# A change to a kernel

A Trainium2 kernel in raw Bass. Each change is traced through the code before it is run; then its result is given, and at the end why.

## The inputs

From the reference program:

~~~python
D_MODEL = 1024
BATCH = 1
SEQ = 1024
DEPTH = 1
DEC_BATCH = 8
DEC_SEQ = 1
PAST_LEN = 2048
PAGE_SIZE = 128
MLA_HEADS = 8
MLA_Q_RANK = 256
MLA_KV_RANK = 128
MLA_NOPE_DIM = 64
MLA_ROPE_DIM = 32
MLA_V_DIM = 64
MLA_LATENT = MLA_KV_RANK + MLA_ROPE_DIM
DIL_PATTERNS = ((128, 1), (512, 4), (2048, 16))
DIL_GROUP_HEADS = 4
DIL_HEADS = DIL_GROUP_HEADS * len(DIL_PATTERNS)
DIL_HEAD_DIM = 64
D_FF = 2816
ROPE_THETA = 10000.0
RMS_EPS = 1e-6
Q_BLOCK = 128
N_BRANCHES = 2
IN_SPLITS = (MLA_Q_RANK, MLA_KV_RANK, MLA_ROPE_DIM,
             DIL_HEADS * DIL_HEAD_DIM, DIL_HEADS * DIL_HEAD_DIM, DIL_HEADS * DIL_HEAD_DIM,
             N_BRANCHES * D_MODEL)
IN_COLS = sum(IN_SPLITS)
kernel_name = "mla_dilated_gated_macaron_step"
~~~

The reference program's inputs, by name, type and shape:

~~~text
x_prompt: float32 [1, 1024, 1024]
x_sample: float32 [8, 1, 1024]
cache_mla: float32 [1, 160, 128, 160]
cache_win0: float32 [1, 8, 128, 2, 4, 64]
cache_win1: float32 [1, 8, 512, 2, 4, 64]
cache_win2: float32 [1, 8, 2048, 2, 4, 64]
page_table: int32 [8, 16]
norm_ffn1: float32 [1, 1024]
ffn1_w_gate: float32 [1, 1024, 2816]
ffn1_w_up: float32 [1, 1024, 2816]
ffn1_w_down: float32 [1, 2816, 1024]
norm_mix: float32 [1, 1024]
w_in: float32 [1, 1024, 4768]
b_gate: float32 [1, 2048]
mla_q_norm: float32 [1, 256]
mla_kv_norm: float32 [1, 128]
mla_w_uq: float32 [1, 256, 768]
mla_w_uk: float32 [1, 128, 8, 64]
mla_w_uv: float32 [1, 128, 8, 64]
w_o_mla: float32 [1, 512, 1024]
w_o_dil: float32 [1, 256, 1024]
w_out: float32 [1, 1024, 1024]
norm_ffn2: float32 [1, 1024]
ffn2_w_gate: float32 [1, 1024, 2816]
ffn2_w_up: float32 [1, 1024, 2816]
ffn2_w_down: float32 [1, 2816, 1024]
norm_final: float32 [1024]
~~~

## The kernel

This version passes the check below. Parts that the changes do not touch are left out, as marked.

~~~python
from contextlib import ExitStack
import numpy as np
import concourse.bass as bass
from concourse import mybir
F32 = mybir.dt.float32
F32R = mybir.dt.float32r
BF16 = mybir.dt.bfloat16
U16 = mybir.dt.uint16
I32 = mybir.dt.int32
ALU = mybir.AluOpType
ACT = mybir.ActivationFunctionType
AX = mybir.AxisListType.X
P = 128
D = 1024
KD = D // P
SEQ = 1024
NS = 8
TOK = SEQ + NS
PAST = 2048
TILES = [(0, 352), (352, 352), (704, 328)]
NT = len(TILES)
TW = 352
DFF = 2816
NF = DFF // P
NPAIR = NF // 2
# ... lines 26 to 33 left out
NPG = PAST // P
LAT = 160
MSCALE = float(96 ** -0.5)
DSCALE = float(HD ** -0.5)
U_FFN = 3 * NF
U_PROJ = U_FFN
N_CHUNK = 16
U_V = U_PROJ + N_CHUNK
U_GATE = U_V + 6
U_MIX = U_GATE + 16
# ... lines 44 to 46 left out
RING = 4
RAW = 2
UW = 1024
PW = 768
G_NORM = [0, 8, 16, 24]
G_Q, G_KV, G_BIAS = 32, 34, 35
N_GAIN = 51
# ... lines 54 to 59 left out
NREC = 8
class Tally:
    def __init__(self, sem):
        self.sem, self.k = sem, 0
    def by(self, instruction):
        instruction.then_inc(self.sem, 1)
        self.k += 1
        return self.k
def build(nc, io):
    with ExitStack() as ctx:
        def sem(name):
            return ctx.enter_context(nc.semaphore(name))
        def sb(name, shape, dt=F32):
            return ctx.enter_context(nc.sbuf_tensor(name, shape, dt))
        rope_m = sb("rope_m", [P, TOK])
        gains = sb("gains", [P, N_GAIN])
        ident = sb("ident", [P, P])
        ones = sb("ones", [P, P])
# ... lines 78 to 80 left out
        eps = sb("eps", [P, 1])
# ... lines 82 to 97 left out
        def at(offset, name, shape, dt=F32):
            n = 4
            for s in shape[1:]:
                n *= s
            assert offset % 32 == 0 and offset + n <= ARENA, (name, offset, n)
            return nc.alloc_sbuf_tensor_at(name, shape, dt, offset=base + offset)
        x = at(123872, "x", [P, KD, TOK])
        raw = at(156896, "raw", [P, RAW, UW])
        w_hi = at(165088, "w_hi", [P, RING, UW], F32R)
        w_lo = at(181472, "w_lo", [P, RING, UW], F32R)
        u_hi = at(0, "u_hi", [P, KD, TOK], F32R)
        u_lo = at(33024, "u_lo", [P, KD, TOK], F32R)
        h_hi = at(66048, "h_hi", [P, 2, 2, TOK], F32R)
        h_lo = at(82560, "h_lo", [P, 2, 2, TOK], F32R)
# ... lines 112 to 118 stand in the diff
        ckv = at(74304, "ckv", [P, TOK])
        kr = at(78432, "kr", [P, TOK])
        stage = at(82560, "stage", [P, 3, TOK])
        v_stage = at(94944, "v_stage", [P, 2, NG * 256])
        wv_hi = at(123872, "wv_hi", [P, 2, UW], F32R)
        wv_lo = at(132064, "wv_lo", [P, 2, UW], F32R)
# ... lines 125 to 130 stand in the diff
        cq_hi = at(131808, "cq_hi", [P, 2, TOK], F32R)
        cq_lo = at(140064, "cq_lo", [P, 2, TOK], F32R)
        ckv_hi = at(148320, "ckv_hi", [P, TOK], F32R)
# ... lines 134 to 192 left out
        ps = ctx.enter_context(nc.psum_tensor("ps", [P, 8, 512], F32))
        x_landed = [sem(f"x_landed{t}") for t in range(NT)]
        x_first_landed = sem("x_first_landed")
        norm_const_landed = sem("norm_const_landed")
# ... lines 197 to 200 left out
        w_hi_done = sem("w_hi_done")
        split_done = sem("split_done")
        unit_used = sem("unit_used")
        sq_done = sem("sq_done")
        acc_done = sem("acc_done")
        ss_ready = sem("ss_ready")
        std_done = sem("std_done")
        r_done = sem("r_done")
# ... lines 209 to 214 stand in the diff
        h_mul = sem("h_mul")
        h_hi_done = sem("h_hi_done")
        h_ready = sem("h_ready")
        down_ready = sem("down_ready")
        down_evac = sem("down_evac")
        proj_ready = sem("proj_ready")
        act_read = sem("act_read")
        dve_read = sem("dve_read")
        rope_mul = sem("rope_mul")
        rope_add = sem("rope_add")
        kr_step = sem("kr_step")
# ... lines 226 to 310 left out
        out_evac = sem("out_evac")
        y_stored = sem("y_stored")
        win_copied = sem("win_copied")
        def tile(t):
            return slice(TILES[t][0], TILES[t][0] + TILES[t][1])
        def sq_event(q, t, m):
            return 24 * q + (NT * m + t if q == 2 else KD * t + m)
        def acc_count(q, t, m):
            return 21 * q + (NT * (m - 1) + t + 1 if q == 2 else (KD - 1) * t + m)
        def sq_place(q, e):
            return (e % NT, e // NT) if q == 2 else (e // KD, e % KD)
        def add_square(eng, V, q, t, m):
            if m == 0:
                return
            e, w = sq_event(q, t, m), TILES[t][1]
            eng.wait_ge(sq_done, e + 1)
            if m == 1:
                if q != 2 and t > 0:
                    eng.wait_ge(acc_done, acc_count(q, t - 1, KD - 1))
# ... lines 330 to 342 stand in the diff
            return slice(first, first + (P - 1) * s + 1, s)
# ... lines 344 to 351 stand in the diff
        N_VST = [4 + 2 * NG, 4]
        def n_rope_add(e):
            return 4 * (e // 3) + e % 3 + 1 + (e % 3 == 2)
# ... lines 355 to 371 left out
        def filler(S):
            i, s = divmod(S, 16)
            j = None
            first = 4 if i == 0 else 0
# ... lines 376 to 403 left out
        def _(sp):
# ... lines 405 to 529 left out
            first = U_MIX + RAW + KD
# ... lines 531 to 542 left out
            for n in range(first + 4 * n_loop, N_UNIT):
                sp.wait_ge(split_done, n - RAW + 1)
# ... lines 545 to 553 left out
        def _(pool):
            def split_unit(n, s, landed, used, to=None):
                hi, lo = to or (w_hi[:, s], w_lo[:, s])
                pool.wait_ge(w_landed[s % RAW], landed)
                if used is not None:
                    pool.wait_ge(unit_used, used)
                nc.gpsimd.tensor_tensor(hi, raw[:, s % RAW], zero[:].to_broadcast([P, UW]),
                                        ALU.add).then_inc(w_hi_done, 1)
                pool.wait_ge(w_hi_done, n + 1)
                nc.gpsimd.tensor_tensor(lo, raw[:, s % RAW], hi.bitcast(F32), ALU.subtract).then_inc(split_done, 1)
            nc.gpsimd.memset(zero[:], 0.0).then_inc(cleared, 1)
# ... lines 565 to 577 stand in the diff
                        split_unit(RING * i + k, k, 32 * i + 16 * (k // RAW + 1), RING * i + k - RING + 1)
            def split_straight(first, end):
                for n in range(first, end):
                    split_unit(n, n % RING, 16 * (n // RAW + 1), n - RING + 1 if n >= RING else None)
# ... lines 582 to 593 stand in the diff
            for n in (U_V + 3, U_V + 4):
                split_unit(n, n % RING, 16 * (n // RAW + 1), None, (wv_hi[:, n - U_V - 3], wv_lo[:, n - U_V - 3]))
            n = U_V + 5
            split_unit(n, n % RING, 16 * (n // RAW + 1), U_V, (w_hi[:, V_SLOT[3]], w_lo[:, V_SLOT[3]]))
            split_units(U_GATE, U_MIX)
            assert U_GATE % RING == 0 and (U_V - 2) % RING == 0
            assert (U_PROJ + 2) % RING == 0 and U_MIX % RING == 0 and U_FFN2 % RING == 0
            for i in range(4):
# ... lines 602 to 604 left out
                nc.gpsimd.tensor_tensor(pw_hi[:], pw_raw[:], zero[:].to_broadcast([P, PW]),
                                        ALU.add).then_inc(pw_hi_done, 1)
                pool.wait_ge(pw_hi_done, i + 1)
                nc.gpsimd.tensor_tensor(pw_lo[:], pw_raw[:], pw_hi[:].bitcast(F32),
                                        ALU.subtract).then_inc(pw_split, 1)
            pool.wait_ge(pv_ready, 16)
            for b in range(NS):
                if b % 2 == 0:
                    pool.wait_ge(latn_landed[b // 2], 16 * 2 * NPG)
                nc.gpsimd.tensor_tensor(kr_nat[:, b].rearrange("p (n f) -> p n f", f=32),
                                        latn[:, latent_slot(b) * NPG:(latent_slot(b) + 1) * NPG, P:LAT],
                                        zero[:].unsqueeze(2).to_broadcast([P, NPG, 32]), ALU.add
                                        ).then_inc(kr_packed, 1)
            for b in range(NS):
                pool.wait_ge(kvd_landed[b], 64)
                if b >= 2:
                    pool.wait_ge(dd_v, b - 1)
# ... lines 622 to 628 stand in the diff
        @block.tensor
        def _(pe):
            mm = nc.tensor.matmul
            def mm3(out, wh, wl, xh, xl, start, stop):
                a = mm(out, wh, xh, start=start, stop=False)
                mm(out, wh, xl, start=False, stop=False)
                return a, mm(out, wl, xh, start=False, stop=stop)
# ... lines 636 to 660 stand in the diff
                    a, b = mm3(ps[:, 6 + j % 2, 0:TILES[t][1]], w_hi[:, s + c, m * P:(m + 1) * P],
                               w_lo[:, s + c, m * P:(m + 1) * P], h_hi[:, par, c, tile(t)],
                               h_lo[:, par, c, tile(t)], c == 0, c == 1)
                    if j == 0 and c == 0:
                        a.then_inc(unit_used, 2)
                b.then_inc(down_ready, 1)
            def down(p, par, n, s):
                pe.wait_ge(split_done, n + 2)
                pe.wait_ge(h_ready, 6 * p + 6)
# ... lines 670 to 672 left out
            def last_down(p, n, q):
                pe.wait_ge(split_done, n + 2)
                pe.wait_ge(h_ready, 6 * p + 6)
# ... lines 676 to 707 stand in the diff
                        if t == at_tile and k == 0:
# ... lines 709 to 719 stand in the diff
                    elif c - 2 == 3:
# ... lines 721 to 727 stand in the diff
                return a, mm(out, u_hi[:, k, cols], wl, start=False, stop=stop)
            for i in range(9):
                cols = slice(i * P, i * P + P) if i < 8 else slice(TOK - P, TOK)
                out01, out2 = ps[:, 6 + i % 2, :], ps[:, 4 + i % 2, 0:256]
                def both(k0, k1):
                    for k in range(k0, k1):
                        if i == 0 and k % 2 == 0:
                            pe.wait_ge(split_done, U_V + (k // 2 + 1 if k < 6 else 6))
# ... lines 736 to 740 left out
                def third():
                    if i == 0:
                        pe.wait_ge(split_done, U_V + 5)
# ... lines 744 to 789 left out
            for i in range(4):
                for k in range(4):
                    def free(t, k=k, i=i):
                        pe.wait_ge(act_read, 12 * i + (A0 + 3 * (k - 2) + t + 1))
                    chunk(4 * i + (U_GATE + k), k, 3 * (k % 2), free, 1)
            pe.wait_ge(c_ready, 3)
            def projection(j, bank):
# ... lines 797 to 799 left out
                if e < 2:
                    half = slice(512 * e, 512 * e + 512)
# ... lines 802 to 817 left out
            def scores(S):
# ... lines 819 to 826 left out
                for a in range(0, n + 1, 4):
                    w = min(4, n + 1 - a) * P
                    bank = 2 * (S % 2) + a // 4
# ... lines 830 to 1069 left out
            def gvalues(s):
# ... lines 1071 to 1082 left out
                for j in range(GH):
                    h = SLOT_HEAD[j]
                    for k in range(2 if two else 1):
                        kt = n - 1 + k if two else n
# ... lines 1087 to 1127 left out
            for m in range(KD):
# ... lines 1129 to 1131 left out
                for t in range(NT):
                    j = NT * m + t
                    bank = 2 * ((j + 2) % 3)
# ... lines 1135 to 1148 left out
            for m in range(KD):
                n = U_OUT + m
                s = n % RING
                pe.wait_ge(split_done, n + 1)
                for t in range(NT):
                    j = NT * m + t
                    if j >= 2:
                        pe.wait_ge(out_evac, j - 1)
                    for k in range(KD):
                        if m == 0:
                            pe.wait_ge(m_ready, NT * k + t + 1)
                        a, b = mm3(ps[:, 6 + j % 2, 0:TILES[t][1]], w_hi[:, s, k * P:(k + 1) * P],
                                   w_lo[:, s, k * P:(k + 1) * P], m_hi[:, k, tile(t)], m_lo[:, k, tile(t)],
                                   k == 0, k == KD - 1)
# ... lines 1163 to 1170 stand in the diff
        def _(act):
            A = nc.scalar.activation
            def square(q, t, m, have):
                have(t, m)
                e = sq_event(q, t, m)
                if e - 24 * q >= 4:
# ... lines 1177 to 1235 stand in the diff
                    w = TILES[t][1]
                    act.wait_ge(gate_ready, 3 * f + (t + 1))
                    if not (isinstance(f, int) and 3 * f + t < 2):
                        act.wait_ge(h_mul, 3 * f + (t - 1))
                    A(silu[:, b, 0:w], ps[:, t, 0:w], ACT.Silu).then_inc(silu_done, 1)
                    act.wait_ge(h_mul, 3 * f + (t + 1))
                    if t == 0 and c == 0 and not (isinstance(p, int) and p < 2):
                        act.wait_ge(down_ready, 24 * p - 23)
# ... lines 1244 to 1251 stand in the diff
                            hidden(4 * i + (f0 + 2 + 2 * half + c), c, 1 - half, 2 * i + (p0 + 1 + half))
            norm(0, lambda t, m: act.wait_ge(x_first_landed if t == 0 and m < KD // 2 else x_landed[t], 16))
            ffn(0)
            norm(1, lambda t, m: act.wait_ge(down_evac, 2 + 24 * NPAIR - 24 + KD * t + m + 1))
            def store_roped(c):
                g, w = divmod(c - 4, 4)
                act.wait_ge(rope_add, 4 * (c - 4) + 4)
# ... lines 1259 to 1286 stand in the diff
            def store_v(i):
                act.wait_ge(v_evac, i + 1)
                if i < 8:
                    act.dma_start(io["v_nat"][i * P:(i + 1) * P], v_stage[:, i % 2]).then_inc(v_stored[i % 2], 16)
                    return
                for g in range(NG):
                    src = v_stage[120:128, i % 2, g * 256:(g + 1) * 256]
                    act.dma_start(io["v_rows"].rearrange("(b h) (g e) -> b g h e", h=GH, g=NG)[:, g],
                                  src.rearrange("b (h e) -> b h e", h=GH)).then_inc(v_stored[i % 2], 16)
                    act.dma_start(win_out[g][:, GROUPS[g][0] - 1, 1].rearrange("b h e -> b (h e)"), src
# ... lines 1297 to 1303 stand in the diff
            for i in range(2, 4):
                store_v(i)
            for k in range(2):
                for t in range(NT):
# ... lines 1308 to 1311 left out
                    bank = t if k == 0 else (3, 0, 1)[t]
# ... lines 1313 to 1317 left out
            act.dma_start(io["ckv_T"], ckv[:]).then_inc(lat_stored, 16)
            act.dma_start(io["kr_T"], kr[64:96, :]).then_inc(lat_stored, 16)
# ... lines 1320 to 1342 left out
            for i in range(4):
                for k in range(4):
# ... lines 1345 to 1349 left out
                    for t in range(NT):
                        w = TILES[t][1]
                        act.wait_ge(proj_ready, 12 * i + (P0 + 3 * k + t + 1))
                        A(stage[:, slot, tile(t)], ps[:, 3 * (k % 2) + t, 0:w], ACT.Sigmoid,
                          bias=bias_col[:, k % 2:k % 2 + 1]).then_inc(act_read, 1)
# ... lines 1355 to 1357 left out
            def projected(j):
# ... lines 1359 to 1361 left out
                bank = (7 if i > 0 else 6 + e if e < 2 else 6 if e == 8 else e - 2)
# ... lines 1363 to 1438 left out
            def decode_exp(r):
                act.wait_ge(dm_v, DM_NEG[r])
                da.by(A(dprobs[:, r], ps[:, 0:4, :].rearrange("p a c -> p (a c)"), ACT.Exp,
                        bias=s_stat[:, r, 3:4], scale=MSCALE, accum_out=s_stat[:, r, 4:5]))
# ... lines 1443 to 1477 left out
            for s in range(24):
# ... lines 1479 to 1481 left out
                for j in range(GH):
                    last = A(gprobs[:, s % 2, 256 * j:256 * j + w],
                             ps[:, 2 * (s % 2) + j // 2, 256 * (j % 2):256 * (j % 2) + w], ACT.Exp,
                             bias=rec[:, s % NREC, 256 + j:257 + j], scale=DSCALE,
# ... lines 1486 to 1492 left out
            A(wgt[:], wgt[:], ACT.Exp).then_inc(cb_act, 1)
            for k in range(4):
                half, c = divmod(k, 2)
                act.wait_ge(oa_ready, k + 1)
                A(od_hi[:, c, half * 512:half * 512 + 512], ps[:, 2 * c + half, :], ACT.Copy).then_inc(od_hi_done, 1)
            A(od_hi[:, :, SEQ:TOK], osd[:], ACT.Copy).then_inc(od_hi_done, 1)
            for j in range(NT * KD):
                m, t = divmod(j, NT)
                act.wait_ge(merged, j + 1)
                A(m_hi[:, m, tile(t)], m32[:, j % 3, 0:TILES[t][1]], ACT.Copy).then_inc(m_hi_done, 1)
            norm(2, lambda t, m: act.wait_ge(out_evac, NT * m + t + 1))
            ffn(1)
            norm(3, lambda t, m: act.wait_ge(down_evac, 2 + 2 * 24 * NPAIR - 24 + KD * t + m + 1))
        @block.vector
        def _(dve):
            V = nc.vector
# ... lines 1509 to 1552 stand in the diff
                    w = TILES[t][1]
                    dve.wait_ge(up_ready, 3 * f + (t + 1))
                    dve.wait_ge(silu_done, 3 * f + (t + 1))
                    if not (isinstance(f, int) and 3 * f + t < 2):
                        dve.wait_ge(h_ready, 3 * f + (t - 1))
                    V.tensor_tensor(h32[:, b, 0:w], ps[:, 3 + t, 0:w], silu[:, b, 0:w], ALU.mult).then_inc(h_mul, 1)
                    if t == NT - 1 and between is not None:
                        between()
                    dve.wait_ge(h_hi_done, 3 * f + (t + 1))
                    V.tensor_tensor(h_lo[:, par, c, tile(t)], h32[:, b, 0:w], h_hi[:, par, c, tile(t)].bitcast(F32),
                                    ALU.subtract).then_inc(h_ready, 1)
            def add_down_block(p, j, m, t):
                dve.wait_ge(down_ready, 24 * p + (j + 2))
                V.scalar_tensor_tensor(x[:, m, tile(t)], ps[:, 6 + j % 2, 0:TILES[t][1]], 0.5, x[:, m, tile(t)],
                                       ALU.mult, ALU.add).then_inc(down_evac, 1)
            def add_down(p):
                for j in range(1, NT * KD):
# ... lines 1570 to 1603 stand in the diff
                    dve.wait_ge(act_read, n_act_read(c, t))
                    if e >= 2:
                        dve.wait_ge(rope_add, n_rope_add(e - 2))
                    V.tensor_tensor(rot[:, e % 2, 0:w], ps[:, bank, 0:w], rope_c[:, tile(t)], ALU.mult
                                    ).then_inc(dve_read, 1)
                    V.tensor_tensor(swapped[:, e % 2, 0:w], swapped[:, e % 2, 0:w], rope_s[:, tile(t)], ALU.mult
# ... lines 1610 to 1618 left out
                    V.tensor_tensor(out, rot[:, e % 2, 0:wp].rearrange("p (i r) -> p r i", r=s),
                                    swapped[:, e % 2, 0:wp].rearrange("p (i r) -> p r i", r=s), ALU.add
                                    ).then_inc(rope_add, 1)
                    if t == NT - 1:
                        V.tensor_tensor(samp[:, c - 4], rot[:, e % 2, wp:w], swapped[:, e % 2, wp:w], ALU.add
                                        ).then_inc(rope_add, 1)
# ... lines 1625 to 1655 left out
            def projected(j):
# ... lines 1657 to 1659 left out
                bank = (7 if i > 0 else 6 + e if e < 2 else 7 if e == 9 else e - 2)
# ... lines 1661 to 1684 left out
            def scale(S):
# ... lines 1686 to 1801 left out
            def dsampled(s):
# ... lines 1803 to 1844 left out
                if s == DD_OWN:
                    dve.wait_ge(dd_pe, 5)
                    for h in range(GH):
                        j = SLOT_HEAD.index(h)
                        half = 64 * (h % 2)
# ... lines 1850 to 1931 left out
            for k in range(4):
                half, c = divmod(k, 2)
# ... lines 1934 to 1945 left out
            for j in range(NT * KD):
                m, t = divmod(j, NT)
                w = TILES[t][1]
                bank = 2 * ((j + 2) % 3)
# ... lines 1950 to 1963 left out
                V.tensor_tensor(m32[:, j % 3, 0:w], y_mla, gated[:, 0:w], ALU.add).then_inc(merged, 1)
# ... lines 1965 to 1967 left out
            for j in range(NT * KD):
                m, t = divmod(j, NT)
                dve.wait_ge(out_ready, j + 1)
                if j == 0:
# ... lines 1972 to 1983 stand in the diff
    def down_cols(a, cols):
        k = a.shape[0] // P
# ... lines 1986 to 2007 left out
    kr = np.concatenate([w_in[:, c_kr:c_q], w_in[:, c_kr + 16:c_q], w_in[:, c_kr:c_kr + 16],
# ... lines 2009 to 2039 left out
def tables():
    pos = np.concatenate([np.arange(SEQ), np.full(NS, PAST)]).astype(np.float32)
    def angles(dim):
        half = dim // 2
# ... lines 2044 to 2050 left out
    rope_m = np.concatenate([c, c, -s, s] * 2)
    i, j = np.arange(P)[:, None], np.arange(P)[None, :]
    seen = np.concatenate([j >= i, j <= i, (j <= i) & ((i - j) % 2 == 0)], axis=1)
# ... lines 2054 to 2116 left out
~~~

## The check

Each version is built for the chip and then run in the instruction-level simulator with its race detector on. The run must end, and the outputs must be finite and agree with the reference within bounds. A version can fail by a data race, a semaphore race, a deadlock, NaN or inf, wrong values, a read of memory that it has not written, or a refusal by the build. The simulator fills memory that was never written with NaN and refuses most reads of bytes that still belong to an earlier tile.

## Change 1, to the kernel above

~~~diff
--- before.py
+++ after.py
@@ -112,7 +112,9 @@
         silu = at(103296, "silu", [P, 2, TW])
         h32 = at(106112, "h32", [P, 2, TW])
         sq = at(90816, "sq", [P, 4, TW])
-        acc = at(103296, "acc", [P, TOK])
+        acc_ffn = at(74304, "acc_ffn", [P, TOK])
+        acc_down = at(103296, "acc_down", [P, TOK])
+        acc_of = [acc_ffn, acc_down, acc_ffn, acc_down]
         rstd = at(111488, "rstd", [P, TOK])
         xn = at(99072, "xn", [P, 3, TW])
         cq = at(66048, "cq", [P, 2, TOK])
@@ -125,6 +127,8 @@
         swapped = at(105344, "swapped", [P, 2, TW])
         rot = at(108160, "rot", [P, 2, TW])
         samp_nat = at(105344, "samp_nat", [NS, 4 * NG, P])
+        kr_rot = at(94944, "kr_rot", [P, TW])
+        kr_swapped = at(96352, "kr_swapped", [P, TW])
         rq = at(111488, "rq", [P, TOK])
         rope_c = at(115616, "rope_c", [P, TOK])
         rope_s = at(119744, "rope_s", [P, TOK])
@@ -209,6 +213,10 @@
         xn_done = sem("xn_done")
         u_hi_done = sem("u_hi_done")
         u_ready = sem("u_ready")
+        raw_hi_done = sem("raw_hi_done")
+        raw_ready = sem("raw_ready")
+        r_applied = sem("r_applied")
+        lat_scaled = sem("lat_scaled")
         gate_ready = sem("gate_ready")
         up_ready = sem("up_ready")
         silu_done = sem("silu_done")
@@ -330,13 +338,15 @@
                 other = sq[:, sq_event(q, t, 0) % 4, 0:w]
             else:
                 eng.wait_ge(acc_done, acc_count(q, t, m - 1))
-                other = acc[:, tile(t)]
-            V.tensor_tensor(acc[:, tile(t)], other, sq[:, e % 4, 0:w], ALU.add).then_inc(acc_done, 1)
+                other = acc_of[q][:, tile(t)]
+            V.tensor_tensor(acc_of[q][:, tile(t)], other, sq[:, e % 4, 0:w], ALU.add).then_inc(acc_done, 1)
         def lower(eng, V, q, t, m):
             e = KD * t + m
             eng.wait_ge(u_hi_done, 24 * q + e + 1)
             V.tensor_tensor(u_lo[:, m, tile(t)], xn[:, e % 3, 0:TILES[t][1]], u_hi[:, m, tile(t)].bitcast(F32),
                             ALU.subtract).then_inc(u_ready, 1)
+        POOL_ADDS = [(2,), (0, 1, 2), (), (1, 2)]
+        SS_BANK = [4, 5, 6]
         def group_tile(g, n):
             s, per = STRIDE[g], SEQ // P // STRIDE[g]
             first = n // per + (n % per) * P * s
@@ -344,8 +354,8 @@
         def prev_tile(g, n):
             return (g == 0 and n > 0) or (g == 1 and n % 2 == 1)
         def n_act_read(c, t):
-            if c < 2:
-                return 2 * t + c + 1
+            if c < 3:
+                return 3 * t + c + 1
             return 3 * (c if c < 3 else c - 1) + t + 1
         def n_dve_read(c, t):
             return 3 * (c - 4) + t + 1
@@ -565,13 +575,24 @@
             nc.gpsimd.memset(eps[:], EPS).then_inc(cleared, 1)
             pool.wait_ge(cleared, 2)
             def norm_adds(q):
-                for t in range(1, NT):
+                for t in POOL_ADDS[q]:
                     for m in range(KD):
                         add_square(pool, nc.gpsimd, q, t, m)
-            def norm_lowers(q):
-                pool.wait_ge(u_ready, 24 * q + 2 * KD)
-                for m in range(KD):
-                    lower(pool, nc.gpsimd, q, 2, m)
+            def scale_latents():
+                G = nc.gpsimd
+                for t in range(NT):
+                    pool.wait_ge(r_done, 3 + t + 1)
+                    pool.wait_ge(act_read, 3 * t + 3)
+                    for c in range(3):
+                        z = cq[:, c, tile(t)] if c < 2 else ckv[:, tile(t)]
+                        if c == 0 and t > 0:
+                            pool.wait_ge(lat_scaled, 2 * t)
+                        last = G.tensor_tensor(z, z, rstd[:, tile(t)], ALU.mult)
+                    last.then_inc(lat_scaled, 1)
+                    pool.wait_ge(lat_scaled, 2 * t + 1)
+                    pool.wait_ge(kr_step, 3 * t + 3)
+                    G.tensor_tensor(kr[64:96, tile(t)], kr[64:96, tile(t)], rstd[64:96, tile(t)], ALU.mult
+                                    ).then_inc(lat_scaled, 1)
             def split_units(first, end):
                 with pool.Fori(first // RING, end // RING) as i:
                     for k in range(RING):
@@ -582,12 +603,12 @@
             split_straight(0, 2)
             norm_adds(0)
             split_straight(2, RING)
-            norm_lowers(0)
             split_units(RING, U_PROJ + 2)
             norm_adds(1)
             split_straight(U_PROJ + 2, U_PROJ + 4)
-            norm_lowers(1)
             split_straight(U_PROJ + 4, U_PROJ + 6)
+            scale_latents()
+            pool.wait_ge(lat_scaled, 6)
             split_units(U_PROJ + 6, U_V - 2)
             split_straight(U_V - 2, U_V + 3)
             pool.wait_ge(x_kept, 16)
@@ -622,7 +643,6 @@
                 nc.gpsimd.tensor_tensor(qk_d[:, b % 2], kv_d[:, :, b, 0:256],
                                         q_b[:, b].rearrange("p (g c) -> p g c", g=NG), ALU.mult).then_inc(dd_pool, 1)
             split_units(U_MIX, U_FFN2 + RING)
-            norm_lowers(2)
             split_units(U_FFN2 + RING, N_UNIT)
             split_straight(N_UNIT // RING * RING, N_UNIT)
             norm_adds(3)
@@ -636,25 +656,36 @@
             def norm(q, t):
                 if q == 0 and t == 0:
                     pe.wait_ge(norm_const_landed, 32)
+                if q == 1 and t == 2:
+                    pe.wait_ge(down_evac, 2 + 24 * NPAIR)
+                if q == 2 and t == 2:
+                    pe.wait_ge(out_evac, NT * KD)
                 pe.wait_ge(acc_done, acc_count(q, t, KD - 1))
-                mm(ps[:, t, 0:TILES[t][1]], ones[:], acc[:, tile(t)], start=True, stop=True).then_inc(ss_ready, 1)
-            def gate_up(f, c, n, s, released, q=None):
-                pe.wait_ge(split_done, n + 2)
+                mm(ps[:, SS_BANK[t] if q < 3 else t, 0:TILES[t][1]], ones[:], acc_of[q][:, tile(t)], start=True, stop=True
+                   ).then_inc(ss_ready, 1)
+            def gate_up(f, c, n, s, released, raw=None, normed=None):
+                pe.wait_ge(split_done, n + 1 if raw is not None else n + 2)
                 for t in range(NT):
-                    if q is not None and t == 1:
-                        norm(q, 2)
                     for j, (bank, ready) in enumerate(((t, gate_ready), (3 + t, up_ready))):
                         if not (isinstance(f, int) and f == 0):
                             pe.wait_ge(silu_done if j == 0 else h_mul, 3 * f + (t - 2))
+                        if raw is not None and t == 0 and j == 1:
+                            pe.wait_ge(split_done, n + 2)
+                        if raw is not None and t > 0 and j == 1:
+                            pe.wait_ge(std_done, 3 * raw + t)
                         for k in range(KD):
-                            if q is not None and j == 0:
-                                pe.wait_ge(u_ready, 24 * q + KD * t + k + 1)
+                            if raw is not None and j == 0:
+                                pe.wait_ge(raw_ready, 24 * raw + KD * t + k + 1)
+                            if normed is not None and j == 0:
+                                pe.wait_ge(u_ready, 24 * normed + KD * t + k + 1)
                             a, b = mm3(ps[:, bank, 0:TILES[t][1]], w_hi[:, s + j, k * P:(k + 1) * P],
                                        w_lo[:, s + j, k * P:(k + 1) * P], u_hi[:, k, tile(t)], u_lo[:, k, tile(t)],
                                        k == 0, k == KD - 1)
                             if released and t == 0 and j == 0 and k == 0:
                                 a.then_inc(unit_used, released)
                         b.then_inc(ready, 1)
+                        if raw is not None and j == (1 if t == 2 else 0):
+                            norm(raw, t)
             def down_block(p, par, s, j, m, t):
                 pe.wait_ge(down_evac, 24 * p + (j + 1))
                 for c in range(2):
@@ -676,32 +707,30 @@
                 for t in range(NT):
                     for m in range(KD):
                         down_block(p, 0, 0, KD * t + m, m, t)
-                        if (t, m) in ((1, 3), (2, 5)):
+                        if q == 3 and (t, m) in ((1, 3), (2, 5)):
                             norm(q, t - 1)
             def ffn(w, n0, released):
                 f0, p0 = w * NF, w * NPAIR
-                gate_up(f0, 0, n0, 0, released, 2 * w)
+                gate_up(f0, 0, n0, 0, released, raw=2 * w)
                 gate_up(f0 + 1, 1, n0 + 2, 2, 2)
                 for i in range((NPAIR - 1) // 2):
                     for half in range(2):
                         s = 2 * half
                         n = 12 * i + (n0 + 4 + 6 * half)
-                        gate_up(4 * i + (f0 + 2 + 2 * half), 0, n, s, 2)
+                        gate_up(4 * i + (f0 + 2 + 2 * half), 0, n, s, 2, normed=2 * w if i + half == 0 else None)
                         gate_up(4 * i + (f0 + 3 + 2 * half), 1, n + 2, (s + 2) % 4, 2)
                         down(2 * i + (p0 + half), half, n + 4, s)
                 last_down(p0 + NPAIR - 1, n0 + 3 * NF - 2, 2 * w + 1)
             pe.sem_inc(down_ready, 1)
-            norm(0, 0)
-            norm(0, 1)
             ffn(0, 0, 0)
-            def chunk(n, s, bank0, free, released, tiles=range(NT), at_tile=0, first=False):
+            def chunk(n, s, bank0, free, released, tiles=range(NT), at_tile=0, ready=None):
                 pe.wait_ge(split_done, n + 1)
                 for t in tiles:
                     if free is not None:
                         free(t)
                     for k in range(KD):
-                        if first:
-                            pe.wait_ge(u_ready, 24 + KD * t + k + 1)
+                        if ready is not None:
+                            pe.wait_ge(ready, 24 + KD * t + k + 1)
                         a, b = mm3(ps[:, bank0 + t, 0:TILES[t][1]], w_hi[:, s, k * P:(k + 1) * P],
                                    w_lo[:, s, k * P:(k + 1) * P], u_hi[:, k, tile(t)], u_lo[:, k, tile(t)],
                                    k == 0, k == KD - 1)
@@ -709,11 +738,17 @@
                             a.then_inc(unit_used, released)
                     b.then_inc(proj_ready, 1)
             for t in range(NT):
-                if t == 1:
-                    norm(1, 2)
-                for c in range(2):
-                    chunk(U_PROJ + c, (U_PROJ + c) % RING, 3 * c, None, 2 - c, (t,), 2 * c, c == 0)
-            for c in range(2, N_CHUNK):
+                for c in range(4):
+                    def free(t, c=c):
+                        if c == 1 and t > 0:
+                            pe.wait_ge(std_done, 3 + t)
+                        if c >= 2:
+                            pe.wait_ge(act_read, n_act_read(c - 2, t))
+                    chunk(U_PROJ + c, (U_PROJ + c) % RING, 3 * (c % 2), free, 2 if c == 0 else 1, (t,),
+                          2 if c > 0 else 0, raw_ready if c == 0 else None)
+                    if c == 0:
+                        norm(1, t)
+            for c in range(4, N_CHUNK):
                 def free(t, c=c):
                     if c - 2 < 3:
                         pe.wait_ge(act_read, n_act_read(c - 2, t))
@@ -721,7 +756,7 @@
                         pe.wait_ge(kr_step, 3 * t + 2)
                     else:
                         pe.wait_ge(dve_read, n_dve_read(c - 2, t))
-                chunk(U_PROJ + c, (U_PROJ + c) % RING, 3 * (c % 2), free, 1)
+                chunk(U_PROJ + c, (U_PROJ + c) % RING, 3 * (c % 2), free, 1, ready=u_ready if c == 4 else None)
             def mm3_tokens(out, k, cols, wh, wl, start, stop):
                 a = mm(out, u_hi[:, k, cols], wh, start=start, stop=False)
                 mm(out, u_lo[:, k, cols], wh, start=False, stop=False)
@@ -1163,8 +1198,6 @@
                         if t == 0 and k == 0:
                             a.then_inc(unit_used, 1)
                     b.then_inc(out_ready, 1)
-            norm(2, 0)
-            norm(2, 1)
             ffn(1, U_FFN2, 1)
             norm(3, 2)
         @block.scalar
@@ -1177,59 +1210,79 @@
                     t4, m4 = sq_place(q, e - 24 * q - 4)
                     act.wait_ge(acc_done, acc_count(q, t4, max(m4, 1)))
                 A(sq[:, e % 4, 0:TILES[t][1]], x[:, m, tile(t)], ACT.Square).then_inc(sq_done, 1)
+            def raw_upper(q, t, m):
+                if q == 0 and t == 0 and m == 0:
+                    act.wait_ge(norm_const_landed, 32)
+                if q == 2 and m == 0:
+                    act.wait_ge(out_evac, NT * (KD - 1) + t + 1)
+                A(u_hi[:, m, tile(t)], x[:, m, tile(t)], ACT.Copy, scale=gains[:, G_NORM[q] + m:G_NORM[q] + m + 1]
+                  ).then_inc(raw_hi_done, 1)
             def root(q, t):
                 act.wait_ge(ss_ready, 3 * q + t + 1)
                 if q == 0 and t == 0:
                     act.wait_ge(cleared, 2)
-                A(rstd[:, tile(t)], ps[:, t, 0:TILES[t][1]], ACT.Sqrt, bias=eps[:], scale=1.0 / D
-                  ).then_inc(std_done, 1)
-            def upper(q, t, m):
-                if q < 3:
+                A(rstd[:, tile(t)], ps[:, SS_BANK[t] if q < 3 else t, 0:TILES[t][1]], ACT.Sqrt, bias=eps[:],
+                  scale=1.0 / D).then_inc(std_done, 1)
+            def upper(q, t):
+                if q == 1:
+                    act.wait_ge(proj_ready, 4 * t + 4)
+                else:
+                    act.wait_ge(up_ready, 3 * (q // 2 * NF + 1) + t + 1)
+                for m in range(KD):
                     e = KD * t + m
                     act.wait_ge(xn_done, 24 * q + e + 1)
                     A(u_hi[:, m, tile(t)], xn[:, e % 3, 0:TILES[t][1]], ACT.Copy).then_inc(u_hi_done, 1)
             def norm(q, have):
-                if q == 2:
+                if q == 0:
+                    for t in range(2):
+                        for m in range(KD):
+                            have(t, m)
+                            raw_upper(q, t, m)
+                        for m in range(KD):
+                            square(q, t, m, have)
+                    root(q, 0)
+                    for m in range(KD):
+                        have(2, m)
+                        raw_upper(q, 2, m)
+                    for m in range(KD):
+                        square(q, 2, m, have)
+                elif q == 1:
+                    for t in range(NT):
+                        for m in range(KD):
+                            square(q, t, m, have)
+                            raw_upper(q, t, m)
+                elif q == 2:
                     for m in range(KD):
                         for t in range(NT):
                             square(q, t, m, have)
+                            if m == KD - 1:
+                                for k in range(KD):
+                                    raw_upper(q, t, k)
+                    root(q, 0)
+                else:
                     for t in range(NT):
-                        root(q, t)
                         for m in range(KD):
-                            upper(q, t, m)
-                    return
-                for m in range(KD):
-                    square(q, 0, m, have)
-                if q == 0:
-                    root(q, 0)
-                    for m in range(KD):
-                        upper(q, 0, m)
-                        square(q, 1, m, have)
-                    for m in range(KD):
-                        square(q, 2, m, have)
-                        if m == 2:
-                            root(q, 1)
-                        if m >= 4:
-                            upper(q, 1, m - 4)
-                    for m in range(4, KD):
-                        upper(q, 1, m)
+                            square(q, t, m, have)
+                            if t > 0 and m == (4, 6)[t - 1]:
+                                root(q, t - 1)
                     root(q, 2)
-                else:
-                    for m in range(KD):
-                        square(q, 1, m, have)
-                        if m == 4:
-                            root(q, 0)
-                    for m in range(KD):
-                        square(q, 2, m, have)
-                        upper(q, 0, m)
-                        if m == 6:
-                            root(q, 1)
-                    for m in range(KD):
-                        upper(q, 1, m)
-                        if m == 5:
-                            root(q, 2)
-                for m in range(KD):
-                    upper(q, 2, m)
+            def first_hidden(q):
+                f0 = q // 2 * NF
+                for c in range(2):
+                    f = f0 + c
+                    for t in range(NT):
+                        b = (c + t) % 2
+                        w = TILES[t][1]
+                        if c == 0 and t > 0:
+                            root(q, t)
+                        act.wait_ge(r_applied, 12 * (q // 2) + 2 * (3 * c + t) + 1)
+                        A(silu[:, b, 0:w], silu[:, b, 0:w], ACT.Silu).then_inc(silu_done, 1)
+                        act.wait_ge(h_mul, 3 * f + (t + 1))
+                        if t == 0 and c == 0 and q > 0:
+                            act.wait_ge(down_ready, 24 * NPAIR - 23)
+                        A(h_hi[:, 0, c, tile(t)], h32[:, b, 0:w], ACT.Copy).then_inc(h_hi_done, 1)
+                        if c == 1:
+                            upper(q, t)
             def hidden(f, c, par, p):
                 for t in range(NT):
                     b = (c + t) % 2
@@ -1244,8 +1297,7 @@
                     A(h_hi[:, par, c, tile(t)], h32[:, b, 0:w], ACT.Copy).then_inc(h_hi_done, 1)
             def ffn(w):
                 f0, p0 = w * NF, w * NPAIR
-                hidden(f0, 0, 0, p0)
-                hidden(f0 + 1, 1, 0, p0)
+                first_hidden(2 * w)
                 with act.Fori(0, (NPAIR - 1) // 2) as i:
                     for half in range(2):
                         for c in range(2):
@@ -1259,28 +1311,27 @@
                 dst = io["q_T"] if w < 2 else io["k_T"]
                 act.dma_start(dst[g, w % 2], stage[:, (c - 4) % 3, 0:SEQ]).then_inc(stored[(c - 4) % 3], 16)
             for t in range(NT):
-                for c in range(2):
-                    act.wait_ge(proj_ready, 2 * t + c + 1)
-                    A(cq[:, c, tile(t)], ps[:, 3 * c + t, 0:TILES[t][1]], ACT.Copy).then_inc(act_read, 1)
-            for c in range(2, N_CHUNK):
-                if c == 3:
-                    continue
+                for c in range(3):
+                    act.wait_ge(proj_ready, 4 * t + c + 1)
+                    z = cq[:, c, tile(t)] if c < 2 else ckv[:, tile(t)]
+                    A(z, ps[:, 3 * (c % 2) + t, 0:TILES[t][1]], ACT.Copy).then_inc(act_read, 1)
+                    if c == 0:
+                        root(1, t)
+                upper(1, t)
+            for c in range(4, N_CHUNK):
                 for t in range(NT):
                     w = TILES[t][1]
                     act.wait_ge(proj_ready, 3 * c + t + 1)
                     bank = 3 * (c % 2) + t
-                    if c == 2:
-                        A(ckv[:, tile(t)], ps[:, bank, 0:w], ACT.Copy).then_inc(act_read, 1)
+                    e = 3 * (c - 4) + t
+                    if e < 2:
+                        act.wait_ge(kr_step, 9)
                     else:
-                        e = 3 * (c - 4) + t
-                        if e < 2:
-                            act.wait_ge(kr_step, 9)
-                        else:
-                            act.wait_ge(rope_add, n_rope_add(e - 2))
-                        for q in range(4):
-                            a, b = 32 * q, 32 * (q ^ 1)
-                            last = A(swapped[a:a + 32, e % 2, 0:w], ps[b:b + 32, bank, 0:w], ACT.Copy)
-                        last.then_inc(act_read, 1)
+                        act.wait_ge(rope_add, n_rope_add(e - 2))
+                    for q in range(4):
+                        a, b = 32 * q, 32 * (q ^ 1)
+                        last = A(swapped[a:a + 32, e % 2, 0:w], ps[b:b + 32, bank, 0:w], ACT.Copy)
+                    last.then_inc(act_read, 1)
                 if c >= 5:
                     store_roped(c - 1)
             store_roped(N_CHUNK - 1)
@@ -1297,7 +1348,7 @@
                                   ).then_inc(v_stored[i % 2], 16)
             for i in range(2):
                 store_v(i)
-            act.wait_ge(act_read, 9)
+            act.wait_ge(lat_scaled, 6)
             for k in range(3):
                 act.wait_ge(stored[k], 16 * 4)
                 A(stage[:, k], cq[:, k] if k < 2 else ckv[:], ACT.Square).then_inc(small_sq, 1)
@@ -1509,44 +1560,79 @@
             def reciprocal(q, t):
                 dve.wait_ge(std_done, 3 * q + t + 1)
                 V.reciprocal(rstd[:, tile(t)], rstd[:, tile(t)]).then_inc(r_done, 1)
+            def raw_lower(q, t):
+                for m in range(KD):
+                    dve.wait_ge(raw_hi_done, 24 * q + KD * t + m + 1)
+                    V.scalar_tensor_tensor(u_lo[:, m, tile(t)], x[:, m, tile(t)],
+                                           gains[:, G_NORM[q] + m:G_NORM[q] + m + 1],
+                                           u_hi[:, m, tile(t)].bitcast(F32), ALU.mult, ALU.subtract
+                                           ).then_inc(raw_ready, 1)
             def normalize(q, t, m):
                 e = KD * t + m
                 if m == 0:
                     dve.wait_ge(r_done, 3 * q + t + 1)
-                if q == 0 and e == 0:
-                    dve.wait_ge(norm_const_landed, 32)
                 if q < 3 and e >= 3:
                     dve.wait_ge(u_ready, 24 * q + e - 2)
                 dst = xn[:, e % 3, 0:TILES[t][1]] if q < 3 else x[:, m, tile(t)]
                 V.scalar_tensor_tensor(dst, x[:, m, tile(t)], gains[:, G_NORM[q] + m:G_NORM[q] + m + 1],
                                        rstd[:, tile(t)], ALU.mult, ALU.mult).then_inc(xn_done, 1)
-                if q < 3 and t < 2 and m > 0:
-                    lower(dve, V, q, t, m - 1)
-            def norm(q, before=None):
-                if q == 0:
-                    for m in range(KD):
-                        add_square(dve, V, q, 0, m)
-                elif q != 2:
-                    for m in range(KD):
-                        before(0, m)
-                        if m > 0:
-                            add_square(dve, V, q, 0, m - 1)
-                    add_square(dve, V, q, 0, KD - 1)
-                    for m in range(KD):
-                        before(1, m)
-                        if m == 6:
-                            reciprocal(q, 0)
+            def normed(q, t):
+                for m in range(KD):
+                    normalize(q, t, m)
+                    if m > 0:
+                        lower(dve, V, q, t, m - 1)
+                lower(dve, V, q, t, KD - 1)
+            def last_norm(before):
+                q = 3
+                for m in range(KD):
+                    before(0, m)
+                    if m > 0:
+                        add_square(dve, V, q, 0, m - 1)
+                add_square(dve, V, q, 0, KD - 1)
+                for m in range(KD):
+                    before(1, m)
+                    if m == 6:
+                        reciprocal(q, 0)
                 for t in range(NT):
-                    if q % 2 == 0 or t == 2:
+                    if t == 2:
                         reciprocal(q, t)
                     for m in range(KD):
-                        if q % 2 and t == 0:
+                        if t == 0:
                             before(2, m)
                         normalize(q, t, m)
-                        if q % 2 and t == 0 and m == 7:
+                        if t == 0 and m == 7:
                             reciprocal(q, 1)
-                    if q < 3 and t < 2:
-                        lower(dve, V, q, t, KD - 1)
+            def first_hidden(q):
+                f0 = q // 2 * NF
+                for c in range(2):
+                    f = f0 + c
+                    for t in range(NT):
+                        b = (c + t) % 2
+                        w = TILES[t][1]
+                        step = 12 * (q // 2) + 2 * (3 * c + t)
+                        if c == 0:
+                            reciprocal(q, t)
+                            dve.wait_ge(r_done, 3 * q + t + 1)
+                        dve.wait_ge(gate_ready, 3 * f + (t + 1))
+                        if f + c + t > 1:
+                            dve.wait_ge(h_mul, 3 * f + (t - 1))
+                        V.tensor_tensor(silu[:, b, 0:w], ps[:, t, 0:w], rstd[:, tile(t)], ALU.mult
+                                        ).then_inc(r_applied, 1)
+                        if q == 2 and c == 0 and t == 0:
+                            raw_lower(q, 2)
+                        dve.wait_ge(up_ready, 3 * f + (t + 1))
+                        dve.wait_ge(silu_done, 3 * f + (t + 1))
+                        if f + c + t > 1:
+                            dve.wait_ge(h_ready, 3 * f + (t - 1))
+                        V.tensor_tensor(h32[:, b, 0:w], ps[:, 3 + t, 0:w], silu[:, b, 0:w], ALU.mult
+                                        ).then_inc(r_applied, 1)
+                        dve.wait_ge(r_applied, step + 2)
+                        V.tensor_tensor(h32[:, b, 0:w], h32[:, b, 0:w], rstd[:, tile(t)], ALU.mult).then_inc(h_mul, 1)
+                        dve.wait_ge(h_hi_done, 3 * f + (t + 1))
+                        V.tensor_tensor(h_lo[:, 0, c, tile(t)], h32[:, b, 0:w], h_hi[:, 0, c, tile(t)].bitcast(F32),
+                                        ALU.subtract).then_inc(h_ready, 1)
+                        if c == 1:
+                            normed(q, t)
             def hidden(f, c, par, between=None):
                 for t in range(NT):
                     b = (c + t) % 2
@@ -1570,34 +1656,48 @@
                     add_down_block(p, j, j // NT, j % NT)
             def ffn(w):
                 f0, p0 = w * NF, w * NPAIR
-                hidden(f0, 0, 0)
-                hidden(f0 + 1, 1, 0)
+                first_hidden(2 * w)
                 with dve.Fori(0, (NPAIR - 1) // 2) as i:
                     for half in range(2):
                         p = 2 * i + (p0 + half)
                         hidden(4 * i + (f0 + 2 + 2 * half), 0, 1 - half)
                         hidden(4 * i + (f0 + 3 + 2 * half), 1, 1 - half, lambda: add_down_block(p, 0, 0, 0))
                         add_down(p)
-                norm(2 * w + 1, lambda t, m: add_down_block(p0 + NPAIR - 1, KD * t + m, m, t))
             dve.sem_inc(down_evac, 2)
-            norm(0)
+            for t in range(2):
+                raw_lower(0, t)
+                for m in range(KD):
+                    add_square(dve, V, 0, t, m)
+            raw_lower(0, 2)
             ffn(0)
+            for t in range(NT):
+                for m in range(KD):
+                    add_down_block(NPAIR - 1, KD * t + m, m, t)
+                if t == 1:
+                    raw_lower(1, 0)
+            raw_lower(1, 1)
+            reciprocal(1, 0)
+            raw_lower(1, 2)
             kt = Tally(kr_step)
-            for c in range(3, N_CHUNK):
+            for t in range(NT):
+                w = TILES[t][1]
+                r = slice(64, 96)
+                dve.wait_ge(proj_ready, 4 * t + 4)
+                if t == 0:
+                    dve.wait_ge(acc_done, acc_count(1, 2, KD - 1))
+                else:
+                    reciprocal(1, t)
+                    dve.wait_ge(kr_step, 3 * t)
+                kt.by(V.tensor_tensor(kr_rot[r, 0:w], ps[0:32, 3 + t, 0:w], rope_m[0:32, tile(t)], ALU.mult))
+                n = kt.by(V.tensor_tensor(kr_swapped[r, 0:w], ps[32:64, 3 + t, 0:w], rope_m[32:64, tile(t)], ALU.mult))
+                dve.wait_ge(kr_step, n)
+                kt.by(V.tensor_tensor(kr[r, tile(t)], kr_rot[r, 0:w], kr_swapped[r, 0:w], ALU.add))
+                normed(1, t)
+            for c in range(4, N_CHUNK):
                 for t in range(NT):
                     w = TILES[t][1]
                     bank = 3 * (c % 2) + t
                     dve.wait_ge(proj_ready, 3 * c + t + 1)
-                    if c == 3:
-                        r = slice(64, 96)
-                        if t >= 2:
-                            dve.wait_ge(kr_step, 3 * (t - 1))
-                        kt.by(V.tensor_tensor(rot[r, t % 2, 0:w], ps[0:32, bank, 0:w], rope_m[0:32, tile(t)], ALU.mult))
-                        n = kt.by(V.tensor_tensor(swapped[r, t % 2, 0:w], ps[32:64, bank, 0:w], rope_m[32:64, tile(t)],
-                                                  ALU.mult))
-                        dve.wait_ge(kr_step, n)
-                        kt.by(V.tensor_tensor(kr[r, tile(t)], rot[r, t % 2, 0:w], swapped[r, t % 2, 0:w], ALU.add))
-                        continue
                     e = 3 * (c - 4) + t
                     g = (c - 4) // 4
                     slot = (c - 4) % 3
@@ -1972,12 +2072,17 @@
                     dve.wait_ge(x_back, 16 * KD)
                 V.tensor_tensor(x[:, m, tile(t)], ps[:, 6 + j % 2, 0:TILES[t][1]], x[:, m, tile(t)], ALU.add
                                 ).then_inc(out_evac, 1)
-                if j >= 2:
+                if 2 <= j < NT * KD - 2:
                     add_square(dve, V, 2, (j - 2) % NT, (j - 2) // NT)
-            for j in range(NT * KD - 2, NT * KD):
-                add_square(dve, V, 2, j % NT, j // NT)
-            norm(2)
+                if j == NT * KD - 3:
+                    add_square(dve, V, 2, 2, KD - 2)
+                    raw_lower(2, 0)
+                    add_square(dve, V, 2, 0, KD - 1)
+            raw_lower(2, 1)
+            for t in (1, 2):
+                add_square(dve, V, 2, t, KD - 1)
             ffn(1)
+            last_norm(lambda t, m: add_down_block(2 * NPAIR - 1, KD * t + m, m, t))
 def order(g):
     return np.arange(SEQ).reshape(-1, STRIDE[g]).T.reshape(-1)
 def weight_stream(w):
~~~

### Trace

1. The hunks in order.
 - Arena: `acc` becomes `acc_ffn` (74304..78432, q 0 and 2) and `acc_down` (103296..107424, q 1 and 3).
 - New `kr_rot` (94944..96352) and `kr_swapped` (96352..97760).
 - New semaphores `raw_hi_done`, `raw_ready`, `r_applied`, `lat_scaled`.
 - `add_square` uses `acc_of`; `POOL_ADDS` and `SS_BANK` (4, 5, 6) are new; `n_act_read` becomes 3t+c+1 for c<3.
 - Pool: lowers removed, `scale_latents` added.
 - PE: `norm`, `gate_up`, `last_down`, `chunk` and the first four projection chunks per tile.
 - ACT: `raw_upper`, new `norm`, `first_hidden`, new evacuations, and `lat_scaled` before the small squares.
 - DVE: `raw_lower`, `normed`, `last_norm`, `first_hidden`, the kr loop and the output tail.

2. Algebra. `raw_upper` gives u_hi = x·g rounded and `raw_lower` gives x·g − u_hi. Without rstd, gate and up are each short by one factor. `silu` takes `ps*rstd` before Silu; `h32` is up·silu, then multiplied by `rstd`. Both factors are restored. cq, ckv and kr are linear in u, and each tile is multiplied by `rstd` once in `scale_latents`. Chunks 4 onward and hidden units from f0+2 use the normalized u. The values agree.

3. Does `acc_ffn` collide with h? h_hi spans 66048..82560, and its par 1 half starts at 74304, exactly `acc_ffn`. `first_hidden` writes par 0 only. Par 1 is first written for f0+2 after `gate_ready` 3f+1, whose matmul follows `norm(q, 2)` on PE. The Trainium skill (TensorE) has matmuls complete in program order, so the last acc read is over. For q=2, the buffers at 74304 during output projection are declared in left-out lines, so that overlap cannot be closed here.

4. `acc_down` covers silu and part of h32. Pool now makes q=1's t=0 adds. Each waits `sq_done`; the square waited `down_evac >= 2+240+1` or more, which DVE raises only after its last `h_lo` subtraction. That orders the overlap.

5. Who increments `acc_done`? For q=0, DVE makes 14, then Pool at t=2, m=1 waits `acc_count(0,1,7)`=14 and makes 7. For q=1, Pool makes 21, reaching 42. DVE waits 42 at the kr loop before q=2's adds. For q=3, DVE makes t=0 and Pool waits for it. The incrementers are never unordered.

6. q=0 startup. ACT does eight raw_uppers, then eight squares; DVE does `raw_lower(0,0)` on `raw_hi_done` 1..8, then adds. Square 4 waits for the add covering square 0, which DVE reaches. PE gate t=0 needs `split_done` 1 and `raw_ready` 1..8, then `norm(0,0)` writes bank 4; up t=0 needs `split_done` 2, already made before `norm_adds(0)`. ACT `root(0,0)` waits `ss_ready` 1. Up t=1 writes bank 4 and waits `std_done` 1; up t=2 writes bank 5 and waits 2. `norm(0,2)` writes bank 6 after up t=2. The first down into bank 6 follows gate_up waits on `silu_done`, and ACT issues `root(0,2)` before silu 3. No bank clash or cycle remains.

7. `first_hidden` slots: b=(c+t)%2 is index i=3c+t mod 2, giving 0,1,0,1,0,1. Rewriting slot b at i waits `h_mul` 3f+t−1 (i−2 complete) and h32 waits `h_ready` likewise. At q=0, `f+c+t > 1` skips only i=0 and 1, since c=1 gives 2+t. `r_applied` counts 1,2 to 11,12; q=2 begins at 12 with `12 * (q // 2)`. The in-place product waits step+2, satisfying the Vector page's warning that its drain does not protect read-after-write.

8. Does the normalized u overwrite raw u too early? `upper(0,t)` waits `up_ready` 3+t+1, so both first hidden units finished tile t. DVE's lower waits `u_hi_done`, so u_lo has the same protection. xn slot e%3 is rewritten after `u_ready` e−2. gate_up(f0+2) waits `u_ready` per k, with `i + half == 0` evaluated in a Python range.

9. Projection counts. PE order per tile is c=0..3, and `proj_ready` is 4t+c+1; ACT waits that value and DVE waits 4t+4. The total is 12, so c=4 starts with 3c+t+1=13. `act_read` is 3t+c+1, total 9, and c=4 yields 10. Chunk 2 waits 3t+1, chunk 3 waits 3t+2, chunk 4 waits 3t+3; chunk 5 waits `kr_step` 3t+2, the two PSUM reads. Banks: `norm(1,0)` writes 4 and c=1, t=1 reuses it after `std_done` 4; bank 5 is reused after 5. `norm(1,2)` into bank 6 waits `down_evac` 2+264. These close.

10. Could Pool and PE wait for each other here? Before `norm_adds(1)`, unit 67 waits `unit_used` 64, raised by the last down's first matmul (32 steps of 2). Squares then proceed. DVE's `raw_lower(1,0)` after t=1 downs needs only ACT squares for t=0 and Pool adds. Chunk 0 raises 66; units 68 and 69 need 65 and 66. Units 70 and 71 need 67 and 68, raised at t=2 by c=1 and c=2. Those need `std_done` 5 and `act_read` 7, neither needing `scale_latents`. `reciprocal(1,0)` before `raw_lower(1,2)` needs `std_done` 4, reachable after ACT's norm(1). No cycle.

11. kr scratch lies over sq slots 2 and 3. At t=0 DVE waits `acc_done` 42, so every square was consumed. At t≥1 `kr_step` 3t protects the single buffer. Pool scales kr after `kr_step` 3t+3, and latents after `act_read` 3t+3 and `r_done` 4+t. `last` increments after three disjoint products. The GPSIMD page warns of stale cross-core reads, but each core starts an instruction only after its share of the previous one, and no partition crosses here. ACT waits `lat_scaled` 6 before reading all three. Other kr readers are in left-out lines; the printed stores follow that wait.

12. Output tail, q=2. At j=21 `out_evac` is 22; DVE adds indices 19 and 20, then `raw_lower(2,0)`. ACT square 21 needs index 17 added and raw_upper needs `out_evac` 22: both true. Squares 22 and 23 need 18 and 19 added. `raw_lower(2,1)` and the last adds follow. `raw_lower(2,2)` comes after the first `r_applied`, which needs gate t=0 and root(2,0), not `raw_lower(2,2)`. PE adds a wait of `out_evac` 24 for bank 6. u_hi tile t is overwritten after block (7,t) was evacuated; the placement of m_hi is not printed.

13. Operands. ACT Copy with a [P,1] scale and immediate bias fits the ScalarE form scale·in+bias. `scalar_tensor_tensor` with a gain column is already used in normalize. Pool touches SBUF only. q=3's root order, (1,4) and (2,6), matches PE's norm points (1,3) and (2,5).

14. Weighing: every printed chain closes. The riskiest access is `acc_ffn` in h_hi's par 1 half, closed for q=0 by the later `gate_ready`; its q=2 occupant and unseen kr readers are residual risk. The forecast is a pass.

Verdict before the run: it passes the check (chance of passing: 77 in 100).

### Result

The version passed the check. It also gave the right result on a Trainium2 chip.

## Why change 1 passed

A near version failed with a data race:

~~~text
RaceCondition: Serialization hazard (Pool instruction with Q7 core 0 reading SBUF partitions 64-79 then Pool instruction with Q7 core 4 reading SBUF partitions 64-79): the earlier instruction is Pool instruction #191 and engine Pool is only synchronized with Pool instructions through #190 when the current instruction issues; two Q7 cores both reading, or both writing, the same 16 SBUF partitions at the same time can corrupt data and hang the Pool engine (seen on trn2 hardware). Make the Pool engine wait for the earlier instruction's completion before it issues the current one.
Earlier instruction:
[cut]
~~~

From that version to this one:

~~~diff
--- before.py
+++ after.py
@@ -609,4 +609,5 @@
             split_straight(U_PROJ + 4, U_PROJ + 6)
             scale_latents()
+            pool.wait_ge(lat_scaled, 6)
             split_units(U_PROJ + 6, U_V - 2)
             split_straight(U_V - 2, U_V + 3)
~~~

The easiest place to break is the Pool product on `kr[64:96, tile(t)]`. The Q7 cores are counted from an operand's start partition, so core 0 serves 64-79 there. The latent products and the weight splits start at partition 0, where core 4 serves 64-79. The message gives the deciding rule: two cores must not both read, or both write, the same 16 partitions at once, so Pool must wait for the earlier instruction's completion.

Three waits keep this. `pool.wait_ge(lat_scaled, 2 * t + 1)` separates a tile's latent products from its kr product. `pool.wait_ge(lat_scaled, 2 * t)` separates that kr product from the next tile's first product. After the loop `lat_scaled` has taken two increments for each of three tiles, and `pool.wait_ge(lat_scaled, 6)` holds back `split_units(U_PROJ + 6, U_V - 2)`.

The near version lacks only that last wait. Its message has core 0 in Pool #191, synchronized only through #190, then core 4 on the same partitions. The earlier one is likely the last kr product and the later one likely the first split; the message as printed names neither. The split's own waits, on `w_landed` and `unit_used`, do not count Pool's kr product. The passing version also gave the right result on a Trainium2 chip; the near version on a chip is not run.

The trace in hindsight. The forecast was right, but it missed the risk the near version exposes. Its pass rested on the counts in steps 5 to 12, which recount correctly.

Step 11 is false in "no partition crosses here": `kr[64:96]` starts at 64, so core 0 serves 64-79, while core 4 serves them in the products starting at 0. The step cited ACT's wait on `lat_scaled` 6 and passed over Pool's own `pool.wait_ge(lat_scaled, 6)`. Step 14 then ranked `acc_ffn` as the riskiest access.

Steps 3, 11 and 12 left the q=2 bytes at 74304, other kr readers and the place of `m_hi` to left-out lines. The pass shows no fault there in the simulated run, and the chip's right result agrees.

To carry over. When a change adds a Pool instruction whose operand starts at a nonzero partition, work out which Q7 core serves each 16 partitions in it and in the Pool instructions before and after, and check for a Pool wait on completion wherever the core differs, including after the helper's last instruction.
